# A change to a kernel

A Trainium2 kernel in Tile. Each change is traced through the code before it is run; then its result is given, and at the end why.

## The inputs

From the reference program:

~~~python
D_MODEL = 2048
BATCH = 1
SEQ = 256
DEPTH = 1
D_CONV = D_MODEL // 2
CONV_WIDTH = 3
N_HEADS = 16
N_KV_HEADS = 4
HEAD_DIM = 64
D_ATTN = N_HEADS * HEAD_DIM
D_KV = N_KV_HEADS * HEAD_DIM
WINDOW = 128
BLOCK = 128
ROPE_THETA = 10000.0
N_BRANCH = 2
D_FF = 5632
EPS = 1e-6
SPLIT_SIZES = (D_CONV, D_CONV, D_CONV, D_ATTN, D_KV, D_KV, D_MODEL, D_MODEL)
SPLIT_POINTS = tuple(int(p) for p in np.cumsum(SPLIT_SIZES)[:-1])
D_IN_PROJ = int(sum(SPLIT_SIZES))
kernel_name = "hybrid_gated_shortconv_swa_convffn"
_drawn_inputs = setup_inputs
def setup_inputs(seed: int = 0) -> dict:
    key = jax.random.key(seed)
    ks = jax.random.split(key, 16)
    f32 = jnp.float32
    def nrm(k, shape, fan_in):
        return jax.random.normal(k, shape, f32) * (fan_in ** -0.5)
    x = jax.random.normal(ks[0], (BATCH, SEQ, D_MODEL), f32)
    return {
        "x": x,
        "norm_mix_g": 1.0 + 0.02 * jax.random.normal(ks[1], (DEPTH, D_MODEL), f32),
        "w_in": nrm(ks[2], (DEPTH, D_MODEL, D_IN_PROJ), D_MODEL),
        "b_gate": 0.02 * jax.random.normal(ks[3], (DEPTH, N_BRANCH * D_MODEL), f32),
        "conv_a_w": nrm(ks[4], (DEPTH, CONV_WIDTH, D_CONV), CONV_WIDTH),
        "w_out_a": nrm(ks[5], (DEPTH, D_CONV, D_MODEL), D_CONV),
        "sink_logits": 0.5 * jax.random.normal(ks[6], (DEPTH, N_HEADS), f32),
        "w_o_attn": nrm(ks[7], (DEPTH, D_ATTN, D_MODEL), D_ATTN),
        "w_mix_out": nrm(ks[8], (DEPTH, D_MODEL, D_MODEL), D_MODEL),
        "norm_ffn_g": 1.0 + 0.02 * jax.random.normal(ks[9], (DEPTH, D_MODEL), f32),
        "ffn_w_up": nrm(ks[10], (DEPTH, D_MODEL, 2 * D_FF), D_MODEL),
        "ffn_conv_w": nrm(ks[11], (DEPTH, CONV_WIDTH, 2 * D_FF), CONV_WIDTH),
        "ffn_conv_b": 0.02 * jax.random.normal(ks[12], (DEPTH, 2 * D_FF), f32),
        "ffn_w_down": nrm(ks[13], (DEPTH, D_FF, D_MODEL), D_FF),
        "norm_final_g": 1.0 + 0.02 * jax.random.normal(ks[14], (D_MODEL,), f32),
    }
def setup_inputs(seed=0):
    import zlib
    import numpy as np
    out = dict(_drawn_inputs(seed))
    spreads = {}
    factors = {'norm_mix_g': 2.88,
     'b_gate': 8.0,
     'sink_logits': 64.0,
     'norm_ffn_g': 12.908,
     'ffn_conv_b': 13.439,
     'norm_final_g': 7.759}
    for name, (base, spread) in spreads.items():
        noise = np.random.default_rng([zlib.crc32(name.encode()), seed]).standard_normal(out[name].shape)
        drawn = base * np.exp(spread * noise) if base else spread * noise
        out[name] = __import__('jax').numpy.asarray(drawn.astype(out[name].dtype))
    for name, factor in factors.items():
        out[name] = (out[name] * factor).astype(out[name].dtype)
    return out
~~~

## The kernel

This version passes the check below.

~~~python
from contextlib import ExitStack
import concourse.bass as bass
import concourse.tile as tile
from concourse import mybir
from concourse._compat import with_exitstack
F32 = mybir.dt.float32
F32R = mybir.dt.float32r
AF = mybir.ActivationFunctionType
ALU = mybir.AluOpType
AX = mybir.AxisListType
PSUM = bass.MemoryType.PSUM
P = 128
D = 2048
T = 256
KT = D // P
D_CONV = 1024
HEADS = 16
HD = 64
D_FF = 5632
FT = D_FF // P
EPS = 1e-6
WINDOW = 128
THETA = 10000.0
CH = 8
V_GMIX = 0
V_GFFN = V_GMIX + KT
V_GFIN = V_GFFN + KT
V_BGATE = V_GFIN + KT
V_CONVA = V_BGATE + 2 * KT
V_FCW = V_CONVA + 3 * 8
V_FCB = V_FCW + 3 * 2 * FT
V_SINK = V_FCB + 2 * FT
V_END = V_SINK + HEADS
C_COS = 0
C_SIN = C_COS + T
C_MASK = C_SIN + T
C_ID = C_MASK + T
C_END = C_ID + P
PAIRS = [(t, 4 + t) for t in range(4)] + [(8 + t, 12 + t) for t in range(4)]
@with_exitstack
def hybrid_block_kernel(ctx: ExitStack, tc: tile.TileContext, xT, w_in, w_oa, w_o, w_mix, w_up, w_dn, vec, cst, out):
    nc = tc.nc
    ctx.enter_context(tc.manual_schedule())
    cpool = ctx.enter_context(tc.tile_pool(name="cpool", bufs=1))
    wpool = ctx.enter_context(tc.tile_pool(name="wpool", bufs=4))
    spool = ctx.enter_context(tc.tile_pool(name="spool", bufs=2))
    lin = ctx.enter_context(tc.tile_pool(name="lin", bufs=4, space=PSUM))
    aps = ctx.enter_context(tc.tile_pool(name="aps", bufs=1, space=PSUM))
    x = cpool.tile([P, KT, T], F32, tag="x", name="x")
    vt = cpool.tile([P, V_END], F32, tag="vt", name="vt")
    ct = cpool.tile([P, C_END], F32, tag="ct", name="ct")
    ones = cpool.tile([P, P], F32, tag="ones", name="ones")
    eps = cpool.tile([P, 1], F32, tag="eps", name="eps")
    nsink = cpool.tile([P, HEADS], F32, tag="nsink", name="nsink")
    ident = ct[:, C_ID : C_ID + P]
    def col(i):
        return vt[:, i : i + 1]
    def by_half(a):
        return a.rearrange("p (s h t) -> p h s t", s=2, h=2)
    box = {}
    def lazy(key, make):
        if key not in box:
            box[key] = make()
        return box[key]
    due, active = [], []
    now, count = [0], [0]
    def at(n, fn):
        due.append((n, count[0], fn))
        count[0] += 1
    def later(n, fn):
        at(now[0] + n, fn)
    def begin(fn, *args):
        g = fn(*args)
        if hasattr(g, "send") and next(g, 0) != 0:
            active.append(g)
    def step():
        for g in list(active):
            if next(g, 0) == 0:
                active.remove(g)
    def finish():
        while active:
            step()
    def run_due():
        step()
        while True:
            ready = sorted(d for d in due if d[0] <= now[0])
            if not ready:
                return
            due.remove(ready[0])
            begin(ready[0][2])
    FETCH, HI, LO = 6, 3, 2
    def run(groups):
        chunks = []
        for size, jobs, pre in groups:
            n = jobs[0][1]
            for k0 in range(0, n, size):
                for i, job in enumerate(jobs):
                    first = pre and (lambda stage, k0, kn, pre=pre, i=i: pre(stage, k0, kn, i))
                    chunks.append((job, k0, min(size, n - k0), first))
        raws, his, los, banks = {}, {}, {}, {}
        def fetch(c):
            (w, *_), k0, kn, pre = chunks[c]
            if pre is not None:
                pre(0, k0, kn)
            raws[c] = wpool.tile([P, CH, P], F32, tag="raw", name="raw", bufs=5)
            nc.sync.dma_start(raws[c][:, :kn, :], w[:, k0 : k0 + kn, :])
        def high(c):
            (_, _, _, _, *halves), k0, kn, pre = chunks[c]
            if pre is not None:
                pre(1, k0, kn)
            if halves:
                his[c] = lazy("last", lambda: cpool.tile([P, FT, P], F32R, tag="B", name="last"))[:, k0 : k0 + kn, :]
            else:
                his[c] = wpool.tile([P, CH, P], F32R, tag="whi", name="whi")
            nc.scalar.copy(his[c][:, :kn, :], raws[c][:, :kn, :])
        def low(c):
            _, k0, kn, pre = chunks[c]
            if pre is not None:
                pre(2, k0, kn)
            los[c] = wpool.tile([P, CH, P], F32R, tag="wlo", name="wlo", bufs=3)
            nc.vector.tensor_tensor(los[c][:, :kn, :], raws.pop(c)[:, :kn, :], his[c][:, :kn, :], op=ALU.subtract)
        nxt = 0
        for c, (job, k0, kn, _) in enumerate(chunks):
            while nxt <= c + FETCH:
                for fn, i in ((fetch, nxt), (high, nxt - FETCH + HI), (low, nxt - FETCH + LO)):
                    if 0 <= i < len(chunks):
                        fn(i)
                nxt += 1
            _, n, rhs, epi, *halves = job
            if k0 == 0:
                banks[id(job)] = lin.tile([P, 2 * T], F32, tag="ps", name="ps")
            ps = banks[id(job)]
            hi, lo = his.pop(c), los.pop(c)
            for k in range(k0, k0 + kn):
                a, i, last = rhs(k), k - k0, k == n - 1
                if not last and not (halves and k):
                    nc.tensor.matmul(ps, hi[:, i, :], a, start=k == 0, stop=False)
                nc.tensor.matmul(ps[:, 0:T], lo[:, i, :], a[:, 0:T], start=False, stop=False)
                if halves and k:
                    nc.tensor.matmul(by_half(ps)[:, 0], hi[:, i, :], by_half(a)[:, 0], start=False, stop=last)
                elif last:
                    nc.tensor.matmul(ps, hi[:, i, :], a, start=False, stop=True)
            now[0] += 1
            run_due()
            if k0 + kn == n:
                begin(epi, banks.pop(id(job)))
        finish()
    def split(dst, src):
        nc.scalar.copy(dst[:, 0:T], src)
        yield 1
        nc.vector.tensor_tensor(dst[:, T : 2 * T], src, dst[:, 0:T], op=ALU.subtract)
    def gsplit_hi(dst, src, g):
        nc.scalar.mul(dst[:, 0:T], src, g)
    def gsplit_lo(dst, src, g):
        nc.vector.scalar_tensor_tensor(dst[:, T : 2 * T], src, g, dst[:, 0:T], op0=ALU.mult, op1=ALU.subtract)
    def total(ps, dst=None):
        b = spool.tile([P, T], F32, tag="evb", name="evb")
        nc.scalar.copy(b, ps[:, T : 2 * T])
        yield 1
        if dst is None:
            dst = spool.tile([P, T], F32, tag="evt", name="evt")
        nc.vector.tensor_tensor(dst, ps[:, 0:T], b, op=ALU.add)
        return dst
    rr = {}
    def inv_rms(parts, r, tag="tp"):
        n = r.shape[-1]
        acc = aps.tile([P, 2 * T], F32, tag=tag, name="nps")[:, 0:n]
        for i, a in enumerate(parts):
            nc.tensor.matmul(acc, ones, a, start=i == 0, stop=i == len(parts) - 1)
        yield 1
        ln = spool.tile([P, T], F32, tag="evb", name="ln")[:, 0:n]
        nc.scalar.activation(ln, acc, AF.Ln, bias=eps)
        v = spool.tile([P, T], F32, tag="evt", name="nv")[:, 0:n]
        nc.vector.tensor_scalar(v, acc, EPS, None, op0=ALU.add)
        r0 = spool.tile([P, T], F32, tag="sq", name="r0")[:, 0:n]
        nc.scalar.activation(r0, ln, AF.Exp, scale=-0.5)
        yield 1
        t = spool.tile([P, T], F32, tag="evs", name="nt")[:, 0:n]
        nc.vector.tensor_tensor(t, r0, r0, op=ALU.mult)
        nc.vector.scalar_tensor_tensor(t, t, -0.5, v, op0=ALU.mult, op1=ALU.mult)
        nc.vector.scalar_tensor_tensor(r, t, 1.5, r0, op0=ALU.add, op1=ALU.mult)
    def new_r(name):
        rr["r"] = cpool.tile([P, T], F32, tag="r", name=name)
        return rr["r"]
    def conv3(dst, src, w0, w1, w2, bias):
        if bias is None:
            nc.scalar.mul(dst, src, w1)
        else:
            nc.scalar.activation(dst, src, AF.Identity, bias=bias, scale=w1)
        yield 1
        nc.vector.scalar_tensor_tensor(dst[:, 1:T], src[:, 0 : T - 1], w0, dst[:, 1:T], op0=ALU.mult, op1=ALU.add)
        nc.vector.scalar_tensor_tensor(
            dst[:, 0 : T - 1], src[:, 1:T], w2, dst[:, 0 : T - 1], op0=ALU.mult, op1=ALU.add
        )
    def sumsq(k, src, acc):
        sq = spool.tile([P, T], F32, tag="sq", name="sq") if k else acc
        nc.gpsimd.tensor_tensor(sq, src, src, op=ALU.mult)
        if k:
            nc.gpsimd.tensor_tensor(acc, acc, sq, op=ALU.add)
    nc.scalar.dma_start(vt[:, 0:V_BGATE], vec[:, 0:V_BGATE])
    nc.vector.memset(ones, 1.0 / D)
    nc.vector.memset(eps, EPS)
    nc.scalar.preload_act_table_set("natural_log_exp_and_others")
    xs = cpool.tile([P, KT, 2 * T], F32R, tag="A", name="xs")
    warm = aps.tile([P, 2 * T], F32, tag="av", name="warm")
    for _ in range(13):
        nc.tensor.matmul(warm[:, 0:P], ones, ones, start=True, stop=True)
    sq1 = cpool.tile([P, KT, T], F32, tag="B", name="sq1")
    def load_x(a, b):
        nc.sync.dma_start(x[:, a:b, :], xT[:, a:b, :])
    def pre_x(stage, k0, kn, i):
        if stage == 0:
            if k0 == 0:
                if i < 2:
                    load_x(2 * i, 2 * i + 2)
            if i == 2 and k0 < 12:
                load_x(k0 + kn, k0 + 2 * kn)
            if k0 == 12 and i == 3:
                nc.sync.dma_start(ct, cst)
                nc.sync.dma_start(vt[:, V_BGATE:], vec[:, V_BGATE:])
            return
        if i < 2:
            for k in range(k0 + 2 * i, k0 + 2 * i + 2):
                if stage == 1 and k % 2 == 0:
                    gsplit_hi(xs[:, k, :], x[:, k, :], col(V_GMIX + k))
                elif stage == 2:
                    if k % 2:
                        nc.vector.tensor_scalar(xs[:, k, 0:T], x[:, k, :], col(V_GMIX + k), None, op0=ALU.mult)
                    gsplit_lo(xs[:, k, :], x[:, k, :], col(V_GMIX + k))
        if i == 1 and stage == 1:
            nc.scalar.square(sq1[:, k0 : k0 + kn, :], x[:, k0 : k0 + kn, :])
            if 0 < k0 < 12:
                nc.gpsimd.tensor_tensor(sq1[:, 0:4, :], sq1[:, 0:4, :], sq1[:, k0 : k0 + kn, :], op=ALU.add)
    cs = {}
    def r1():
        nc.vector.tensor_tensor(sq1[:, 0:4, :], sq1[:, 0:4, :], sq1[:, 12:16, :], op=ALU.add)
        nc.vector.tensor_tensor(sq1[:, 0:2, :], sq1[:, 0:2, :], sq1[:, 2:4, :], op=ALU.add)
        yield 1
        yield 1
        yield from inv_rms([sq1[:, 0, :], sq1[:, 1, :]], new_r("r1"))
        for name, c in (("cos", C_COS), ("sin", C_SIN)):
            cs[name] = ct[:, c : c + T]
            nc.vector.tensor_tensor(cs[name], cs[name], rr["r"], op=ALU.mult)
        nc.vector.tensor_scalar(nsink, vt[:, V_SINK : V_SINK + HEADS], -1.0, None, op0=ALU.mult)
    p0 = ctx.enter_context(ExitStack())
    def scaled(ps, dst=None):
        t = yield from total(ps)
        if dst is None:
            dst = spool.tile([P, T], F32, tag="evs", name="evs")
        nc.vector.tensor_tensor(dst, t, rr["r"], op=ALU.mult)
        return dst
    p1 = p0.enter_context(tc.tile_pool(name="p1", bufs=1))
    qs = p1.tile([P, 4, 2, 2, T], F32R, tag="qs", name="qs")
    kh = p1.tile([P, 2, 2, T], F32R, tag="kh", name="kh")
    kl = p1.tile([P, 2, 2, T], F32R, tag="kl", name="kl")
    vtok = p1.tile([P, 2, T], F32, tag="vtok", name="vtok")
    def rope(raw):
        yield 1
        rot = p1.tile([P, 2, T], F32, tag="rot", name="rot")
        rcos = p1.tile([P, 2, T], F32, tag="rcos", name="rcos")
        for s, d in ((32, 0), (0, 32), (96, 64), (64, 96)):
            nc.sync.dma_start(rot[d : d + 32], raw[s : s + 32])
        for i in range(2):
            nc.vector.tensor_tensor(rcos[:, i, :], raw[:, i, :], cs["cos"], op=ALU.mult)
        yield 1
        yield 1
        two = p1.tile([P, 2, 2, T], F32, tag="two", name="two")
        for i in range(2):
            nc.vector.tensor_tensor(rot[:, i, :], rot[:, i, :], cs["sin"], op=ALU.mult)
        for e in range(2):
            h = slice(64 * e, 64 * e + 64)
            nc.vector.tensor_tensor(two[h, e], rcos[h], rot[h], op=ALU.add)
        yield 1
        for e in range(2):
            nc.sync.dma_start(two[64 - 64 * e : 128 - 64 * e, e], two[64 * e : 64 * e + 64, e])
        yield 1
        yield 1
        return two
    def rope_k(raw):
        two = yield from rope(raw)
        nc.scalar.copy(kh, two)
        yield 1
        nc.vector.tensor_tensor(kl, two, kh, op=ALU.subtract)
    def rope_q(raw, t):
        two = yield from rope(raw)
        q = qs[:, t // 2]
        nc.scalar.copy(q, two)
        yield 1
        for e in range(2):
            h = slice(64 - 64 * e, 128 - 64 * e)
            nc.vector.tensor_tensor(q[h, e], two[h, e], q[h, e], op=ALU.subtract)
    def epi_qk(i, ps):
        if i % 2 == 0:
            box["qk"] = p1.tile([P, 2, T], F32, tag="qkraw", name="qkraw", bufs=2)
        raw = box["qk"]
        yield from total(ps, raw[:, i % 2, :])
        if i == 1:
            yield 1
            yield from rope_k(raw)
        elif i % 2 == 1:
            yield from rope_q(raw, i - 3)
    def epi_v(i, ps):
        v = p1.tile([P, T], F32, tag="vraw", name="vraw", bufs=2)
        yield from scaled(ps, v)
        yield 1
        yield 1
        tp = aps.tile([P, 2, T], F32, tag="tp", name="vtp")
        for b in range(2):
            nc.tensor.transpose(tp[:, b, 0:P], v[:, b * P : (b + 1) * P], ident)
        yield 1
        nc.scalar.copy(vtok[:, :, i * P : (i + 1) * P], tp[:, :, 0:P])
    probs = {}
    mask = ct[:, C_MASK : C_MASK + T]
    def att_scores(t, e):
        kv = t // 4
        sc = aps.tile([P, 2, T], F32, tag=f"s{e}", name=f"s{e}")
        for n in range(2):
            q = qs[:, t // 2, e, t % 2, n * P : (n + 1) * P]
            nc.tensor.matmul(sc[:, n, :], q, kh[:, e, kv, :], start=True, stop=False)
            nc.tensor.matmul(sc[:, n, :], q, kl[:, e, kv, :], start=False, stop=True)
        h = PAIRS[t][e]
        sink, ns = col(V_SINK + h), nsink[:, h : h + 1]
        flat = sc.rearrange("p n t -> p (n t)")
        nc.vector.tensor_tensor(flat[:, P : 3 * P], flat[:, P : 3 * P], mask, op=ALU.add)
        st = p1.tile([P, 8], F32, tag="st", name="st", bufs=4)
        mx, nm, den, es = (st[:, 2 * i : 2 * i + 2] for i in range(4))
        nc.vector.tensor_reduce(mx, sc, axis=AX.X, op=ALU.max, negate=True)
        nc.vector.tensor_scalar(nm, mx, HD**-0.5, ns, op0=ALU.mult, op1=ALU.min)
        yield 1
        p = p1.tile([P, 2, T], F32, tag="p", name="p", bufs=3)
        for n in range(2):
            nc.scalar.activation(
                p[:, n, :], sc[:, n, :], AF.Exp, bias=nm[:, n : n + 1], scale=HD**-0.5, accum_out=den[:, n : n + 1]
            )
        nc.scalar.activation(es, nm, AF.Exp, bias=sink)
        yield 1
        nc.vector.tensor_tensor(den, den, es, op=ALU.add)
        nc.vector.reciprocal(den, den)
        for n in range(2):
            nc.vector.tensor_scalar(p[:, n, :], p[:, n, :], den[:, n : n + 1], None, op0=ALU.mult)
        probs[t, e] = p
    def att_turn(t, e):
        p = probs.pop((t, e))
        tp = aps.tile([P, 2, T], F32, tag="tp", name="ptp")
        for b in range(2):
            for n in range(2):
                nc.tensor.transpose(tp[:, b, n * P : (n + 1) * P], p[:, n, b * P : (b + 1) * P], ident)
        yield 1
        pT = p1.tile([P, 2, T], F32, tag="pT", name="pT", bufs=2)
        nc.scalar.copy(pT, tp)
        probs[t, e] = pT
    def att_out(t):
        kv = t // 4
        o = aps.tile([P, 2 * T], F32, tag="av", name="av")
        pT = [probs.pop((t, e)) for e in range(2)]
        for b in range(2):
            for e in range(2):
                v0 = 128 * kv + 64 * e
                nc.tensor.matmul(
                    o[64 * e : 64 * e + 64, 0:T], vtok[:, b, v0 : v0 + HD], pT[e][:, b, :], start=b == 0, stop=b == 1
                )
        yield 1
        yield from split(box["B"][:, 8 + t, :], o[:, 0:T])
    conv = {}
    def epi_conv(j, what, ps):
        z = p1.tile([P, T], F32, tag="cvz", name=f"cv{what}", bufs=4)
        conv[what] = z
        yield from scaled(ps, z)
        if what == "v":
            u = conv["c"]
            nc.vector.tensor_tensor(u, u, z, op=ALU.mult)
            yield 1
            y = p1.tile([P, T], F32, tag="cvz", name="cvy", bufs=4)
            conv["y"] = y
            yield from conv3(y, u, col(V_CONVA + j), col(V_CONVA + 8 + j), col(V_CONVA + 16 + j), None)
        elif what == "b":
            y = conv["y"]
            nc.vector.tensor_tensor(y, y, z, op=ALU.mult)
            yield 1
            yield from split(box["B"][:, j, :], y)
    xr = lambda k: xs[:, k, :]
    def start_b():
        box["B"] = cpool.tile([P, 16, 2 * T], F32R, tag="B", name="ya_att")
    first = []
    for i in range(2):
        first.append((w_in[i], KT, xr, lambda ps, i=i: epi_qk(i, ps)))
    for i in range(2):
        first.append((w_in[2 + i], KT, xr, lambda ps, i=i: epi_v(i, ps)))
    at(12, r1)
    groups = [(4, first, pre_x)]
    def single(w, n, rhs, epi, size=CH):
        return (size, [(w, n, rhs, epi)], None)
    for i in range(8):
        groups.append(single(w_in[4 + i], KT, xr, lambda ps, i=i: epi_qk(2 + i, ps)))
    for j in range(8):
        for w, what in enumerate("cvb"):
            groups.append(single(w_in[12 + 3 * j + w], KT, xr, lambda ps, j=j, what=what: epi_conv(j, what, ps)))
    at(16, start_b)
    for t in range(8):
        for n, fn in (
            (0, lambda t=t: att_scores(t, 0)),
            (3, lambda t=t: att_scores(t, 1)),
            (5, lambda t=t: att_turn(t, 0)),
            (8, lambda t=t: att_turn(t, 1)),
            (10, lambda t=t: att_out(t)),
        ):
            at(29 + 22 * t // 4 + n, fn)
    def start_gates():
        p0.close()
        p1b = p0.enter_context(tc.tile_pool(name="p1b", bufs=1))
        return p1b.tile([P, 2 * KT, T], F32, tag="gates", name="gates")
    def epi_gate(i, ps):
        z = yield from scaled(ps)
        yield 1
        gates = lazy("gates", start_gates)
        nc.scalar.activation(gates[:, i, :], z, AF.Sigmoid, bias=col(V_BGATE + i))
    def epi_ya(m, ps):
        t = yield from total(ps)
        gates = box["gates"]
        nc.vector.tensor_tensor(gates[:, m, :], gates[:, m, :], t, op=ALU.mult)
    merged = lambda: lazy("m", lambda: cpool.tile([P, KT, 2 * T], F32R, tag="A", name="ms"))
    hsplit = lambda: lazy("h", lambda: cpool.tile([P, KT, 2 * T], F32R, tag="B", name="hs"))
    def epi_yb(m, ps):
        gates = box["gates"]
        t = yield from total(ps)
        nc.vector.tensor_tensor(t, t, gates[:, KT + m, :], op=ALU.mult)
        nc.vector.tensor_tensor(t, t, gates[:, m, :], op=ALU.add)
        yield 1
        yield from split(merged()[:, m, :], t)
    acc2 = spool.tile([P, T], F32, tag="acc", name="acc2", bufs=1)
    def epi_mix(m, ps):
        yield 1
        for i in range(2):
            nc.vector.tensor_tensor(x[:, m, :], x[:, m, :], ps[:, i * T : i * T + T], op=ALU.add)
        yield 1
        gsplit_hi(hsplit()[:, m, :], x[:, m, :], col(V_GFFN + m))
        sumsq(m, x[:, m, :], acc2)
        if m == KT - 1:
            later(3, r2)
        yield 1
        gsplit_lo(hsplit()[:, m, :], x[:, m, :], col(V_GFFN + m))
    for i in range(2 * KT):
        groups.append(single(w_in[36 + i], KT, xr, lambda ps, i=i: epi_gate(i, ps)))
    for m in range(KT):
        groups.append(single(w_oa[m], 8, lambda k: box["B"][:, k, :], lambda ps, m=m: epi_ya(m, ps)))
        groups.append(single(w_o[m], 8, lambda k: box["B"][:, 8 + k, :], lambda ps, m=m: epi_yb(m, ps)))
    def outer_first(jobs, n):
        groups.append((4, jobs[:n], None))
        groups.extend((CH, [job], None) for job in jobs[n:])
    outer_first([(w_mix[m], KT, lambda k: merged()[:, k, :], lambda ps, m=m: epi_mix(m, ps)) for m in range(KT)], 3)
    def start_ffn():
        p0.close()
        box["p2"] = p0.enter_context(tc.tile_pool(name="p2", bufs=1))
        actA = cpool.tile([P, KT, 2 * T], F32R, tag="A", name="actA")
        actC = box["p2"].tile([P, FT - KT, 2 * T], F32R, tag="actC", name="actC")
        return actA, actC
    def act(k):
        actA, actC = box["act"]
        return actA[:, k, :] if k < KT else actC[:, k - KT, :]
    half = {}
    def r2():
        yield from inv_rms([acc2], new_r("r2"))
    def epi_up(i, which, ps):
        c = i + which * FT
        t = yield from scaled(ps)
        yield 1
        lazy("act", start_ffn)
        p2 = box["p2"]
        y = p2.tile([P, T], F32, tag=f"up{which}", name=f"up{which}", bufs=2)
        yield from conv3(y, t, col(V_FCW + c), col(V_FCW + 2 * FT + c), col(V_FCW + 4 * FT + c), col(V_FCB + c))
        if which == 0:
            yield 1
            s = p2.tile([P, T], F32, tag="sg", name="sg", bufs=2)
            half[i] = s
            nc.scalar.activation(s, y, AF.Sigmoid)
            yield 1
            nc.vector.tensor_tensor(s, s, y, op=ALU.mult)
        else:
            s = half.pop(i)
            nc.vector.tensor_tensor(s, s, y, op=ALU.mult)
            yield 1
            yield from split(act(i), s)
    def epi_dn(m, ps):
        yield 1
        if m == 0:
            box["acc3"] = spool.tile([P, T], F32, tag="acc", name="acc3", bufs=1)
            nc.scalar.preload_act_table_set("natural_log_exp_and_others")
        h = x[:, m, :]
        for i in range(2):
            nc.vector.tensor_tensor(h, h, ps[:, i * T : i * T + T], op=ALU.add)
        sumsq(m, h, box["acc3"])
        nc.scalar.mul(h, h, col(V_GFIN + m))
    def finale(ps):
        m, H = KT - 1, T // 2
        r, acc, hi = new_r("r3"), box["acc3"], box["last"]
        more = lin.tile([P, 2 * T], F32, tag="ps", name="more")[:, 0:T]
        def second(a, b):
            for k in range(a, b):
                nc.tensor.matmul(more, hi[:, k, :], by_half(act(k))[:, 1], start=k == 1, stop=k == FT - 1)
        def add(h, part):
            nc.vector.tensor_tensor(h, h, part, op=ALU.add)
        for half in range(2):
            cols = slice(half * H, half * H + H)
            h = x[:, m, cols]
            if half == 0:
                add(h, by_half(ps)[:, 0, 0])
                add(h, by_half(ps)[:, 0, 1])
                second(1, 16)
            else:
                add(h, more[:, 0:H])
                add(h, more[:, H : 2 * H])
            sq = spool.tile([P, T], F32, tag="sq", name="sq")[:, 0:H]
            nc.scalar.square(sq, h)
            for i, _ in enumerate(inv_rms([acc[:, cols], sq], r[:, cols], tag=("tp", "av")[half])):
                if half == 0 and i == 0:
                    second(16, FT)
                    add(x[:, m, H:T], by_half(ps)[:, 1, 0])
                    add(x[:, m, H:T], by_half(ps)[:, 1, 1])
            nc.scalar.mul(h, h, col(V_GFIN + m))
            for i, (a, b) in enumerate(((0, 1), (1, 4), (4, 8), (8, 12), (12, 16))):
                eng = nc.gpsimd if half == 0 and a == 8 else nc.vector
                y = x[:, a:b, cols]
                eng.tensor_tensor(y, y, r[:, cols].unsqueeze(1).to_broadcast([P, b - a, H]), op=ALU.mult)
                (nc.scalar if half and i % 2 else nc.sync).dma_start(out[half, :, a:b, :], y)
    jobs = []
    for i in range(FT):
        for which in range(2):
            epi = lambda ps, i=i, which=which: epi_up(i, which, ps)
            jobs.append((w_up[2 * i + which], KT, lambda k: hsplit()[:, k, :], epi))
    outer_first(jobs, 3)
    jobs = [(w_dn[m], FT, act, lambda ps, m=m: epi_dn(m, ps)) for m in range(KT - 1)]
    outer_first(jobs + [(w_dn[KT - 1], FT, act, finale, True)], 2)
    run(groups)
    assert not due, due
def _constants():
    import numpy as np
    half = HD // 2
    inv = np.float32(THETA) ** (-np.arange(half, dtype=np.float32) / np.float32(half))
    ang = (np.arange(T, dtype=np.float32)[:, None] * inv[None, :]).astype(np.float32).astype(np.float64)
    p = np.arange(P)
    c = np.zeros((P, C_END), np.float32)
    c[:, C_COS : C_COS + T] = np.cos(ang).T[p % half]
    sign = np.where(p % HD < half, -1.0, 1.0)[:, None]
    c[:, C_SIN : C_SIN + T] = sign * np.sin(ang).T[p % half]
    q, k = p[:, None], np.arange(P)[None, :]
    c[:, C_MASK : C_MASK + P] = np.where(k + P - q <= WINDOW, 0.0, -1e30)
    c[:, C_MASK + P : C_MASK + T] = np.where(q + P - k <= WINDOW, 0.0, -1e30)
    c[:, C_ID : C_ID + P] = np.eye(P)
    return c
def _layout(a):
    import numpy as np
    def tiles(w):
        k, n = w.shape
        return np.ascontiguousarray(w.reshape(k // P, P, n // P, P).transpose(2, 1, 0, 3))
    def cols(v):
        return v.reshape(-1, P).T
    w = a["w_in"][0]
    cv, dc = 3 * D_CONV, D_CONV
    q0, k0, v0, g0 = cv, cv + 1024, cv + 1280, cv + 1536
    heads = [h for pair in PAIRS for h in pair]
    order = list(range(k0, k0 + 256)) + list(range(v0, v0 + 256))
    for h in heads:
        order += range(q0 + HD * h, q0 + HD * (h + 1))
    for j in range(8):
        for base in (dc, 2 * dc, 0):
            order += range(base + P * j, base + P * (j + 1))
    order += range(g0, g0 + 2 * D)
    up = []
    for i in range(FT):
        up += list(range(P * i, P * (i + 1))) + list(range(D_FF + P * i, D_FF + P * (i + 1)))
    att = [HD * h + d for h in heads for d in range(HD)]
    f32 = np.float32
    vec = np.concatenate(
        [
            cols(a["norm_mix_g"][0]),
            cols(a["norm_ffn_g"][0]),
            cols(a["norm_final_g"]),
            cols(a["b_gate"][0]),
            cols(a["conv_a_w"][0]),
            cols(a["ffn_conv_w"][0]),
            cols(a["ffn_conv_b"][0]),
            np.broadcast_to(a["sink_logits"][0], (P, HEADS)),
        ],
        axis=1,
    )
    return {
        "xT": np.ascontiguousarray(a["x"][0].T.reshape(KT, P, T).transpose(1, 0, 2)),
        "w_in": tiles(w[:, order]),
        "w_oa": tiles(a["w_out_a"][0]),
        "w_o": tiles(a["w_o_attn"][0][att, :]),
        "w_mix": tiles(a["w_mix_out"][0]),
        "w_up": tiles(a["ffn_w_up"][0][:, up]),
        "w_dn": tiles(a["ffn_w_down"][0]),
        "vec": np.ascontiguousarray(vec),
        "cst": _constants(),
    }
def kernel(**inputs):
    import numpy as _np
    import concourse.bacc as _bacc
    import concourse.tile as _tile
    from concourse.bass_utils import run_bass_kernel_spmd as _run
    nc = _bacc.Bacc("TRN2", target_bir_lowering=False, num_devices=1)
    arrays, args = {}, []
    for name, a in _layout({k: _np.asarray(v) for k, v in inputs.items()}).items():
        arrays[f"in_{name}_dram"] = a
        args.append(nc.dram_tensor(f"in_{name}_dram", a.shape, F32, kind="ExternalInput").ap())
    args.append(nc.dram_tensor("out_0_dram", (2, P, KT, T // 2), F32, kind="ExternalOutput").ap())
    with _tile.TileContext(nc) as tc:
        hybrid_block_kernel(tc, *args)
    r = _run(nc, [arrays], core_ids=[0])
    o = r.results[0]["out_0_dram"]
    return _np.ascontiguousarray(o.transpose(0, 3, 2, 1)).reshape(1, T, D)
~~~

## The check

Each version is built for the chip and then run in the instruction-level simulator with its race detector on. The run must end, and the outputs must be finite and agree with the reference within bounds. A version can fail by a data race, a semaphore race, a deadlock, NaN or inf, wrong values, a read of memory that it has not written, or a refusal by the build. The simulator fills memory that was never written with NaN and refuses most reads of bytes that still belong to an earlier tile. Tile gives a tile its slot at its first write; tiles of one tag take their slots in the order in which the code first writes them, while other ready work may be reordered; a deadlock over slots is found when the kernel is built.

## Change 1, to the kernel above

~~~diff
--- before.py
+++ after.py
@@ -22,8 +22,8 @@
 WINDOW = 128
 THETA = 10000.0
 CH = 8
-V_GMIX = 0
-V_GFFN = V_GMIX + KT
+WIDE = 6
+V_GFFN = 0
 V_GFIN = V_GFFN + KT
 V_BGATE = V_GFIN + KT
 V_CONVA = V_BGATE + 2 * KT
@@ -38,7 +38,7 @@
 C_END = C_ID + P
 PAIRS = [(t, 4 + t) for t in range(4)] + [(8 + t, 12 + t) for t in range(4)]
 @with_exitstack
-def hybrid_block_kernel(ctx: ExitStack, tc: tile.TileContext, xT, w_in, w_oa, w_o, w_mix, w_up, w_dn, vec, cst, out):
+def hybrid_block_kernel(ctx: ExitStack, tc: tile.TileContext, xT, w_wide, w_in, w_oa, w_o, w_mix, w_up, w_dn, vec, cst, out):
     nc = tc.nc
     ctx.enter_context(tc.manual_schedule())
     cpool = ctx.enter_context(tc.tile_pool(name="cpool", bufs=1))
@@ -46,7 +46,8 @@
     spool = ctx.enter_context(tc.tile_pool(name="spool", bufs=2))
     lin = ctx.enter_context(tc.tile_pool(name="lin", bufs=4, space=PSUM))
     aps = ctx.enter_context(tc.tile_pool(name="aps", bufs=1, space=PSUM))
-    x = cpool.tile([P, KT, T], F32, tag="x", name="x")
+    xg = cpool.tile([P, KT + KT * T], F32, tag="x", name="x")
+    x = xg[:, KT:].rearrange("p (k t) -> p k t", t=T)
     vt = cpool.tile([P, V_END], F32, tag="vt", name="vt")
     ct = cpool.tile([P, C_END], F32, tag="ct", name="ct")
     ones = cpool.tile([P, P], F32, tag="ones", name="ones")
@@ -89,50 +90,68 @@
             due.remove(ready[0])
             begin(ready[0][2])
     FETCH, HI, LO = 6, 3, 2
+    bank_tags = {}
     def run(groups):
         chunks = []
-        for size, jobs, pre in groups:
+        for size, jobs, wide in groups:
             n = jobs[0][1]
+            if wide:
+                w, pre = wide
+                for k in range(n):
+                    stage = lambda s, k=k, pre=pre: pre(s, k)
+                    chunks.append((w[k], [(job, k) for job in jobs], stage))
+                continue
             for k0 in range(0, n, size):
-                for i, job in enumerate(jobs):
-                    first = pre and (lambda stage, k0, kn, pre=pre, i=i: pre(stage, k0, kn, i))
-                    chunks.append((job, k0, min(size, n - k0), first))
+                k1 = min(n, k0 + size)
+                for job in jobs:
+                    chunks.append((job[0][:, k0:k1, :], [(job, k) for k in range(k0, k1)], None))
         raws, his, los, banks = {}, {}, {}, {}
+        def pieces(c):
+            n = len(chunks[c][1])
+            return ((0, 2), (2, n)) if c == 0 else ((0, n),)
         def fetch(c):
-            (w, *_), k0, kn, pre = chunks[c]
+            w, blocks, pre = chunks[c]
             if pre is not None:
-                pre(0, k0, kn)
+                pre(0)
             raws[c] = wpool.tile([P, CH, P], F32, tag="raw", name="raw", bufs=5)
-            nc.sync.dma_start(raws[c][:, :kn, :], w[:, k0 : k0 + kn, :])
+            nc.sync.dma_start(raws[c][:, : len(blocks), :], w)
         def high(c):
-            (_, _, _, _, *halves), k0, kn, pre = chunks[c]
+            _, blocks, pre = chunks[c]
             if pre is not None:
-                pre(1, k0, kn)
+                pre(1)
+            (_, _, _, _, *halves), k0 = blocks[0]
             if halves:
-                his[c] = lazy("last", lambda: cpool.tile([P, FT, P], F32R, tag="B", name="last"))[:, k0 : k0 + kn, :]
+                last = lazy("last", lambda: cpool.tile([P, FT, P], F32R, tag="B", name="last"))
+                his[c] = last[:, k0 : k0 + len(blocks), :]
             else:
                 his[c] = wpool.tile([P, CH, P], F32R, tag="whi", name="whi")
-            nc.scalar.copy(his[c][:, :kn, :], raws[c][:, :kn, :])
+            for a, b in pieces(c):
+                nc.scalar.copy(his[c][:, a:b, :], raws[c][:, a:b, :])
         def low(c):
-            _, k0, kn, pre = chunks[c]
+            _, blocks, pre = chunks[c]
             if pre is not None:
-                pre(2, k0, kn)
+                pre(2)
             los[c] = wpool.tile([P, CH, P], F32R, tag="wlo", name="wlo", bufs=3)
-            nc.vector.tensor_tensor(los[c][:, :kn, :], raws.pop(c)[:, :kn, :], his[c][:, :kn, :], op=ALU.subtract)
+            raw = raws.pop(c)
+            for a, b in pieces(c):
+                nc.vector.tensor_tensor(los[c][:, a:b, :], raw[:, a:b, :], his[c][:, a:b, :], op=ALU.subtract)
         nxt = 0
-        for c, (job, k0, kn, _) in enumerate(chunks):
+        for c, (_, blocks, _) in enumerate(chunks):
             while nxt <= c + FETCH:
                 for fn, i in ((fetch, nxt), (high, nxt - FETCH + HI), (low, nxt - FETCH + LO)):
                     if 0 <= i < len(chunks):
                         fn(i)
                 nxt += 1
-            _, n, rhs, epi, *halves = job
-            if k0 == 0:
-                banks[id(job)] = lin.tile([P, 2 * T], F32, tag="ps", name="ps")
-            ps = banks[id(job)]
             hi, lo = his.pop(c), los.pop(c)
-            for k in range(k0, k0 + kn):
-                a, i, last = rhs(k), k - k0, k == n - 1
+            ended = []
+            for i, (job, k) in enumerate(blocks):
+                _, n, rhs, epi, *halves = job
+                if k == 0:
+                    tag = bank_tags.get(id(job))
+                    pool = aps if tag else lin
+                    banks[id(job)] = pool.tile([P, 2 * T], F32, tag=tag or "ps", name="ps")
+                ps = banks[id(job)]
+                a, last = rhs(k), k == n - 1
                 if not last and not (halves and k):
                     nc.tensor.matmul(ps, hi[:, i, :], a, start=k == 0, stop=False)
                 nc.tensor.matmul(ps[:, 0:T], lo[:, i, :], a[:, 0:T], start=False, stop=False)
@@ -140,10 +159,12 @@
                     nc.tensor.matmul(by_half(ps)[:, 0], hi[:, i, :], by_half(a)[:, 0], start=False, stop=last)
                 elif last:
                     nc.tensor.matmul(ps, hi[:, i, :], a, start=False, stop=True)
+                if last:
+                    ended.append(job)
             now[0] += 1
             run_due()
-            if k0 + kn == n:
-                begin(epi, banks.pop(id(job)))
+            for job in ended:
+                begin(job[3], banks.pop(id(job)))
         finish()
     def split(dst, src):
         nc.scalar.copy(dst[:, 0:T], src)
@@ -197,47 +218,42 @@
         nc.gpsimd.tensor_tensor(sq, src, src, op=ALU.mult)
         if k:
             nc.gpsimd.tensor_tensor(acc, acc, sq, op=ALU.add)
-    nc.scalar.dma_start(vt[:, 0:V_BGATE], vec[:, 0:V_BGATE])
     nc.vector.memset(ones, 1.0 / D)
     nc.vector.memset(eps, EPS)
     nc.scalar.preload_act_table_set("natural_log_exp_and_others")
     xs = cpool.tile([P, KT, 2 * T], F32R, tag="A", name="xs")
-    warm = aps.tile([P, 2 * T], F32, tag="av", name="warm")
-    for _ in range(13):
+    warm = aps.tile([P, 2 * T], F32, tag="tp", name="warm")
+    for _ in range(10):
         nc.tensor.matmul(warm[:, 0:P], ones, ones, start=True, stop=True)
     sq1 = cpool.tile([P, KT, T], F32, tag="B", name="sq1")
-    def load_x(a, b):
-        nc.sync.dma_start(x[:, a:b, :], xT[:, a:b, :])
-    def pre_x(stage, k0, kn, i):
+    x_pieces = {0: (0, 1), 1: (1, 2), 2: (2, 4), 4: (4, 6), 6: (6, 8), 8: (8, 12), 12: (12, 16)}
+    def pre_x(stage, k):
         if stage == 0:
-            if k0 == 0:
-                if i < 2:
-                    load_x(2 * i, 2 * i + 2)
-            if i == 2 and k0 < 12:
-                load_x(k0 + kn, k0 + 2 * kn)
-            if k0 == 12 and i == 3:
+            if k in x_pieces:
+                a, b = x_pieces[k]
+                cols = slice(KT + a * T if a else 0, KT + b * T)
+                nc.sync.dma_start(xg[:, cols], xT[:, cols])
+            if k == KT - 1:
                 nc.sync.dma_start(ct, cst)
-                nc.sync.dma_start(vt[:, V_BGATE:], vec[:, V_BGATE:])
-            return
-        if i < 2:
-            for k in range(k0 + 2 * i, k0 + 2 * i + 2):
-                if stage == 1 and k % 2 == 0:
-                    gsplit_hi(xs[:, k, :], x[:, k, :], col(V_GMIX + k))
-                elif stage == 2:
-                    if k % 2:
-                        nc.vector.tensor_scalar(xs[:, k, 0:T], x[:, k, :], col(V_GMIX + k), None, op0=ALU.mult)
-                    gsplit_lo(xs[:, k, :], x[:, k, :], col(V_GMIX + k))
-        if i == 1 and stage == 1:
-            nc.scalar.square(sq1[:, k0 : k0 + kn, :], x[:, k0 : k0 + kn, :])
-            if 0 < k0 < 12:
-                nc.gpsimd.tensor_tensor(sq1[:, 0:4, :], sq1[:, 0:4, :], sq1[:, k0 : k0 + kn, :], op=ALU.add)
+                nc.sync.dma_start(vt, vec)
+        elif stage == 1:
+            gsplit_hi(xs[:, k, :], x[:, k, :], xg[:, k : k + 1])
+            q = {5: 0, 9: 4, 13: 8, 15: 12}.get(k)
+            if q is not None:
+                nc.scalar.square(sq1[:, q : q + 4, :], x[:, q : q + 4, :])
+        else:
+            gsplit_lo(xs[:, k, :], x[:, k, :], xg[:, k : k + 1])
+            q = {11: 4, 14: 8}.get(k)
+            if q is not None:
+                nc.vector.tensor_tensor(sq1[:, 0:4, :], sq1[:, 0:4, :], sq1[:, q : q + 4, :], op=ALU.add)
     cs = {}
     def r1():
         nc.vector.tensor_tensor(sq1[:, 0:4, :], sq1[:, 0:4, :], sq1[:, 12:16, :], op=ALU.add)
-        nc.vector.tensor_tensor(sq1[:, 0:2, :], sq1[:, 0:2, :], sq1[:, 2:4, :], op=ALU.add)
-        yield 1
-        yield 1
-        yield from inv_rms([sq1[:, 0, :], sq1[:, 1, :]], new_r("r1"))
+        for n in (2, 1):
+            nc.vector.tensor_tensor(sq1[:, 0:n, :], sq1[:, 0:n, :], sq1[:, n : 2 * n, :], op=ALU.add)
+        yield 1
+        yield 1
+        yield from inv_rms([sq1[:, 0, :]], new_r("r1"))
         for name, c in (("cos", C_COS), ("sin", C_SIN)):
             cs[name] = ct[:, c : c + T]
             nc.vector.tensor_tensor(cs[name], cs[name], rr["r"], op=ALU.mult)
@@ -295,7 +311,6 @@
         raw = box["qk"]
         yield from total(ps, raw[:, i % 2, :])
         if i == 1:
-            yield 1
             yield from rope_k(raw)
         elif i % 2 == 1:
             yield from rope_q(raw, i - 3)
@@ -381,21 +396,35 @@
     xr = lambda k: xs[:, k, :]
     def start_b():
         box["B"] = cpool.tile([P, 16, 2 * T], F32R, tag="B", name="ya_att")
-    first = []
-    for i in range(2):
-        first.append((w_in[i], KT, xr, lambda ps, i=i: epi_qk(i, ps)))
-    for i in range(2):
-        first.append((w_in[2 + i], KT, xr, lambda ps, i=i: epi_v(i, ps)))
-    at(12, r1)
-    groups = [(4, first, pre_x)]
+    def after(n, epi):
+        def go(ps):
+            for _ in range(n):
+                yield 1
+            yield from epi(ps)
+        return go
+    def qk(i):
+        return lambda ps: epi_qk(i, ps)
+    def cv(j, what):
+        return lambda ps: epi_conv(j, what, ps)
+    first = [
+        (None, KT, xr, qk(0)),
+        (None, KT, xr, qk(1)),
+        (None, KT, xr, after(1, lambda ps: epi_v(0, ps))),
+        (None, KT, xr, after(1, lambda ps: epi_v(1, ps))),
+        (None, KT, xr, after(2, cv(0, "c"))),
+        (None, KT, xr, after(3, cv(0, "v"))),
+    ]
+    assert len(first) == WIDE
+    for job, tag in zip(first[3:], ("s0", "s1", "av")):
+        bank_tags[id(job)] = tag
+    at(14, r1)
+    groups = [(None, first, (w_wide, pre_x))]
     def single(w, n, rhs, epi, size=CH):
         return (size, [(w, n, rhs, epi)], None)
-    for i in range(8):
-        groups.append(single(w_in[4 + i], KT, xr, lambda ps, i=i: epi_qk(2 + i, ps)))
-    for j in range(8):
-        for w, what in enumerate("cvb"):
-            groups.append(single(w_in[12 + 3 * j + w], KT, xr, lambda ps, j=j, what=what: epi_conv(j, what, ps)))
-    at(16, start_b)
+    rest = [qk(2 + i) for i in range(8)] + [cv(0, "b")] + [cv(j, what) for j in range(1, 8) for what in "cvb"]
+    for i, epi in enumerate(rest):
+        groups.append(single(w_in[i], KT, xr, epi))
+    at(20, start_b)
     for t in range(8):
         for n, fn in (
             (0, lambda t=t: att_scores(t, 0)),
@@ -404,7 +433,7 @@
             (8, lambda t=t: att_turn(t, 1)),
             (10, lambda t=t: att_out(t)),
         ):
-            at(29 + 22 * t // 4 + n, fn)
+            at(29 + 21 * t // 4 + n, fn)
     def start_gates():
         p0.close()
         p1b = p0.enter_context(tc.tile_pool(name="p1b", bufs=1))
@@ -440,7 +469,7 @@
         yield 1
         gsplit_lo(hsplit()[:, m, :], x[:, m, :], col(V_GFFN + m))
     for i in range(2 * KT):
-        groups.append(single(w_in[36 + i], KT, xr, lambda ps, i=i: epi_gate(i, ps)))
+        groups.append(single(w_in[len(rest) + i], KT, xr, lambda ps, i=i: epi_gate(i, ps)))
     for m in range(KT):
         groups.append(single(w_oa[m], 8, lambda k: box["B"][:, k, :], lambda ps, m=m: epi_ya(m, ps)))
         groups.append(single(w_o[m], 8, lambda k: box["B"][:, 8 + k, :], lambda ps, m=m: epi_yb(m, ps)))
@@ -558,10 +587,13 @@
     cv, dc = 3 * D_CONV, D_CONV
     q0, k0, v0, g0 = cv, cv + 1024, cv + 1280, cv + 1536
     heads = [h for pair in PAIRS for h in pair]
-    order = list(range(k0, k0 + 256)) + list(range(v0, v0 + 256))
+    wide = list(range(k0, k0 + 256)) + list(range(v0, v0 + 256))
+    wide += list(range(dc, dc + P)) + list(range(2 * dc, 2 * dc + P))
+    order = []
     for h in heads:
         order += range(q0 + HD * h, q0 + HD * (h + 1))
-    for j in range(8):
+    order += range(0, P)
+    for j in range(1, 8):
         for base in (dc, 2 * dc, 0):
             order += range(base + P * j, base + P * (j + 1))
     order += range(g0, g0 + 2 * D)
@@ -570,9 +602,9 @@
         up += list(range(P * i, P * (i + 1))) + list(range(D_FF + P * i, D_FF + P * (i + 1)))
     att = [HD * h + d for h in heads for d in range(HD)]
     f32 = np.float32
+    x = a["x"][0].T.reshape(KT, P, T).transpose(1, 0, 2)
     vec = np.concatenate(
         [
-            cols(a["norm_mix_g"][0]),
             cols(a["norm_ffn_g"][0]),
             cols(a["norm_final_g"]),
             cols(a["b_gate"][0]),
@@ -584,7 +616,8 @@
         axis=1,
     )
     return {
-        "xT": np.ascontiguousarray(a["x"][0].T.reshape(KT, P, T).transpose(1, 0, 2)),
+        "xT": np.concatenate([cols(a["norm_mix_g"][0]), x.reshape(P, KT * T)], axis=1),
+        "w_wide": np.ascontiguousarray(w[:, wide].reshape(KT, P, WIDE, P)),
         "w_in": tiles(w[:, order]),
         "w_oa": tiles(a["w_out_a"][0]),
         "w_o": tiles(a["w_o_attn"][0][att, :]),
~~~

### Trace

1. Hunks in order.
- Constants: `V_GMIX` leaves `vt`; `WIDE = 6`; new argument `w_wide`.
- `xg` [P, 16+4096], tag "x": gains in columns 0:16, `x` a view of the rest.
- `run`: a chunk becomes (weights, blocks, pre); 16 wide chunks of 6 blocks; chunk 0 copies in two pieces; banks come from `lin` or `aps` through `bank_tags`; epilogues start from `ended`.
- Early `vt` DMA removed; `warm` moves to tag "tp", 10 matmuls.
- `pre_x` rewritten; `r1` folds `sq1` to one row.
- `epi_qk` loses a yield before `rope_k`.
- `first` has 6 jobs, three on "s0", "s1", "av"; `r1` at 14, `start_b` at 20; attention at 29+21t//4+n; gate index `len(rest)+i`.
- `_layout`: `wide`, `order`, `vec`, `xT`, `w_wide`.

2. Layout. `w[:, wide]` is [2048, 768]; reshaped (16, 128, 6, 128), `w[k]` is [P, 6, P], matching `raws[c][:, :6, :]`. Blocks: k, k, v, v, c0 (`dc`), v0 (`2*dc`), as in `first`. `order`: 8 q tiles, b0 (`range(0, P)`), 21 conv tiles, 32 gates; `rest` has 8+1+21 = 30, so gates start at `w_in[30]`. Dict order xT, w_wide, w_in matches the signature. Non-wide chunks keep their old order. All agree.

3. Loads of `x`. With FETCH 6, HI 3, LO 2, trip `nxt` issues fetch(nxt), high(nxt-3), low(nxt-4), at c = nxt-6. `x_pieces` covers rows 0..15, and piece 0 spans columns 0:272, including the gains. Row k loads at fetch ≤ k, before high(k). `xg[:, k:k+1]` is an fp32 [P,1] SBUF scalar on partition 0, legal for `scalar.mul` and `scalar_tensor_tensor`. With the early DMA removed, does `vt` get read unwritten? `vt` and `ct` load at fetch(15), c=9; the first read is in `r1`, from now=14. Closed.

4. Sum of squares. Squares are issued at high(5), (9), (13), (15) for q = 0, 4, 8, 12; their rows loaded at fetch 2, 6, 8, 12. Adds occur at low(11) (nxt 15, after the q=4 square at nxt 12) and low(14) (nxt 18, after q=8 at nxt 16). The q=12 square is at nxt 18, c=12; `r1` begins at now=14, after chunk 13. It adds 12:16, then folds n=2 and n=1: all 16 rows once.

5. Timeline; after chunk c, now=c+1 and active generators step in list order. `r1`: 14 begin, 15 yield, 16 matmul into "tp" (`warm` has no readers), 17 Ln/Exp, 18 Newton step, cos/sin scaling, `nsink`. The wide epilogues begin at 16, after `r1` in `active`. `new_r("r1")` sets `rr["r"]` at 16; its write is at 18.

6. Is `r` read before it is written? `epi_v` under `after(1)`: 16 yield, 17 `total` copy, 18 add and multiply by `rr["r"]`. `r1` steps first at 18, so the write precedes. `cv(0,"c")` multiplies at 19, `cv(0,"v")` at 20. `rope_k` without its yield: qk(1) copies at 16, adds at 17 and enters `rope`'s first yield, reads `cs["cos"]` at 18, after `r1` set and scaled it in the same step. The order holds by list position.

7. PSUM. `lin` has 4 banks, `aps` has tp, av, s0, s1; each new tile is [P, 512] fp32, one bank; total stays 8. The six wide groups sit in six different banks, so no `start=True` clears another group's bits. `lin` holds qk0, qk1, v0; chunk 16 takes the fourth. Chunk 18 (issued after step 18) needs qk0's bank, read out at 17; chunk 20 needs qk1's; chunk 22 needs v0's, read at 18. "s0" is free by 18, "s1" by 19, "av" by 20, against first attention uses at 29, 32, 39.

8. Tag "evb" in `spool`, bufs=2, now has more users at once. Allocations in issue order:
- now=16: qk(0) `b0`, qk(1) `b1`, both `nc.scalar.copy`. Both slots taken.
- now=17, `r1` first: `ln` by `nc.scalar.activation(ln, acc, AF.Ln...)` needs `b0`'s slot. `b0`'s reader, qk(0)'s vector add, is issued later in this step. `r1`'s vector instruction ahead of it, `tensor_scalar(v, acc, EPS...)`, needs only `acc`, an "evt" slot and possibly a bank-ordering edge after the Ln read of the same bank.
- now=17: v0 `b2`, v1 `b3`.

9. The bank edge. `ln` (ScalarE) and `v` (VectorE) both read `acc` in bank "tp". The Trainium skill, PSUM — Partial Sum Buffer, states that two engines reading one bank and quadrant together collide, reads included; Tile serialises any such pair within one tile, so `v` waits for Ln. Under `tc.manual_schedule()`, if the vector queue keeps issue order, the chain is: Ln needs a slot, the slot needs qk(0)'s add, the add sits behind `v`, `v` waits for Ln. That closes a cycle. If ready work may pass `v`, the add runs and this link opens. In the passing code `r1` ran Ln at 15, before the epilogues at 16, so this overlap is new.

10. Take the reordering case and follow "evb" further. `ln` takes `b0`'s slot and is freed by the Exp into `r0`. `b2` takes `b1`'s slot after qk(1)'s add. `b3` takes `ln`'s slot after Exp, earlier on ScalarE. At 18: v0's add frees `b2`, v1's add frees `b3`; cv c's `b4` follows. qk(2)'s epilogue begins at 18 (`b5`); at 19 cv v's `b6` is issued in list order after cv c's add, which frees `b4`. No further cycle.

11. Tags "evt", "evs" in that case. "evt": `v` (17), v0's `t` (18), v1's `t` (18) needs `v`'s slot, whose reader is `r1`'s Newton step, issued earlier at 18. "evs" holds only `nt`. "cvz" (4): c0, v0, y0 at 21; b0 arrives at 35 (chunks 32–33), then c1 finds a slot free, c0 having been consumed by `conv3` at 22. `conv["y"]` is still y0 for `cv(0,"b")`.

12. `start_b` at 20 makes the tag "B" tile; `sq1` is last read at 16; first write by `cv(0,"b")` near 36. Attention t needs q tile t//2: qk(3) ends at now=20, `rope_q` finishes by 28, before 29; t=2 at 39, t=6 at 60 are later than their ropes (qk(9) ends 32). Last `att_out(7)` at 75, its split at 76–77; gate 0 ends at chunk 77, now=78, and `start_gates` comes at 80. The last `cv(7,"b")` begins at 76 and ends at 79. Closed.

13. Weighing. Layout, loads, banks and values close. The one open fault is step 9: Ln waits for an "evb" slot whose release lies behind `v` on VectorE, and `v` waits for Ln. The kernel enters `manual_schedule`, and its yields exist to place instructions in queue order, which suggests the order is kept; the lines defining that mode are left out. If kept, the cycle is certain and the build should report a slot deadlock; if the add may pass `v`, the version should pass. The forecast is deadlock.

Verdict before the run: it deadlocks (chance of passing: 36 in 100).

### Result

The version deadlocked.

~~~text
DeadlockException: Deadlock detected!
Tile ln_501 (needed by I-502, InstActivation from kernel.py::193) is waiting for a slot of tag 'evb' of pool 'spool' (bufs=2); all of that tag's slots are held by evb_474, evb_476.
Tile ps_570 (needed by I-571, InstMatmult from kernel.py::156) is waiting for a slot of tag 'ps' (without tag= or offset=, a tile's tag is its name) of pool 'lin' (bufs=4); all of that tag's slots are held by ps_144, ps_147, ps_150, ps_484.
If the tiles on a line above must be live at the same time, raise bufs= for their tag or give some of them another tag.
  line 641, in kernel: with _tile.TileContext(nc) as tc:
~~~

## Trying a fix

Step 9 found it: `ln_501` is the Ln at now=17, and `evb_474` and `evb_476` are the copies `b0` and `b1`; `ps_570` is likely the stalled consequence. Ln must be issued before both copies, so `r1` starts one chunk earlier.

~~~diff
--- before.py
+++ after.py
@@ -418,5 +418,5 @@
     for job, tag in zip(first[3:], ("s0", "s1", "av")):
         bank_tags[id(job)] = tag
-    at(14, r1)
+    at(13, r1)
     groups = [(None, first, (w_wide, pre_x))]
     def single(w, n, rhs, epi, size=CH):
~~~

Ln and Exp come at 16, ahead of the copies, so `b1` waits only for an Exp already issued. The q=12 square precedes chunk 12's matmuls, so starting at 13 still sums all rows. The remaining risk is `vtp`: both V transposes come at 20 in one "tp" slot, but ScalarE's copy at 21 does not depend on PE work behind the second transpose, so it should free the slot. Chance of passing: 87 in 100.

The patched version passed the check.

The run confirms that starting `r1` at 13 clears the deadlock; the patched version was not run on a chip. The order cures the fault. It gives up one chunk between the q=12 square and the fold. The try's "Ln must be issued before both copies" is false: one free "evb" slot suffices. `bufs=` of "evb", or the tag of `ln`, is another place to mend.

## Why change 1 failed

The rule comes from the code and the message: with `bufs=2`, a third "evb" tile waits for a release. Under `tc.manual_schedule()`, qk(0)'s add, queued behind a `v` that likely waits for Ln over bank "tp", frees nothing.

In the earlier kernel qk(0) copied at 13 and added at 14, so Ln at 15 found only qk(1)'s tile held.

On a chip. The build stops while the instructions are being ordered, so no program exists and nothing reaches a chip.

The trace in hindsight. Steps 8 and 9 decided it.

Step 9 is false in "before the epilogues at 16": in the earlier kernel the four first jobs ended at chunks 12 to 15, so their epilogues began at 13, 14, 15 and 16. Staggering protected Ln there.

Steps 9 and 13 rested on a guess about `tc.manual_schedule()`, whose lines are left out. The result settles that the adds did not free a slot ahead of Ln, so the reordering case of steps 10 and 11 did not arise. The wait of `v` on Ln stays likely, not named. The trace named no second fault, and the patched version showed none.

To carry over. When a change moves the first write or the last use of tiles that share a pool tag, as when several epilogues come to start in one step, count the live tiles of that tag against `bufs` at each step it touches. For a tile that must wait, check whether the instruction that frees its slot is queued behind the waiting write or behind one that depends on it.
